# A change to a kernel

A Trainium2 kernel in Tile. Each change is traced through the code before it is run; then its result is given, and at the end why.

## The reference

~~~python
import numpy as np
def setup_inputs():
    batch, seq_len, vocab = 8, 1024, 8192
    logits = np.random.randn(batch, seq_len, vocab).astype(np.float32)
    labels = np.random.randint(0, vocab, (batch, seq_len)).astype(np.int32)
    return {
        "logits": logits,
        "labels": labels,
    }
def reference(logits: np.ndarray, labels: np.ndarray) -> np.ndarray:
    logits_max = np.max(logits, axis=-1, keepdims=True)
    exp_logits = np.exp(logits - logits_max)
    softmax = exp_logits / np.sum(exp_logits, axis=-1, keepdims=True)
    batch, seq_len, vocab = logits.shape
    one_hot = np.zeros_like(logits)
    batch_idx = np.arange(batch)[:, None]
    seq_idx = np.arange(seq_len)[None, :]
    one_hot[batch_idx, seq_idx, labels] = 1.0
    return (softmax - one_hot).astype(np.float32)
import numpy as _np_drawn
_drawn = setup_inputs
def setup_inputs():
    _np_drawn.random.seed(115843249)
    return _drawn()
~~~

## The kernel

This version passes the check below.

~~~python
from contextlib import ExitStack
import concourse.bass as bass
import concourse.tile as tile
from concourse import mybir
from concourse._compat import with_exitstack
P = 128
G = 2
SLOTS = 3
R = SLOTS * G
LAST = 4
@with_exitstack
def kernel_body(
    ctx: ExitStack,
    tc: tile.TileContext,
    logits: bass.AP,
    labels: bass.AP,
    out: bass.AP,
):
    nc = tc.nc
    fp32 = mybir.dt.float32
    i32 = mybir.dt.int32
    i16 = mybir.dt.int16
    Act = mybir.ActivationFunctionType
    Alu = mybir.AluOpType
    x_nv = logits.flatten_outer_dims()
    o_nv = out.flatten_outer_dims()
    N, V = x_nv.shape
    T = N // P
    B = T // G
    lab_bp = labels.rearrange("a b -> (a b)").rearrange("(b q) -> b q", q=G * P)
    x_b = x_nv.rearrange("(b p j) v -> b p j v", p=P, j=G)
    o_b = o_nv.rearrange("(b p j) v -> b p j v", p=P, j=G)
    const = ctx.enter_context(tc.tile_pool(name="const", bufs=1))
    psum = ctx.enter_context(tc.tile_pool(name="psum", bufs=1, space=bass.MemoryType.PSUM))
    X = const.tile([P, SLOTS, G, V], fp32)
    lab_raw = const.tile([B, G * P], labels.dtype)
    lab_f = const.tile([B, G, P], fp32)
    ident = const.tile([B, B], fp32)
    lab = const.tile([P, G, B], fp32)
    m, s, r = (const.tile([P, T], fp32, name=n) for n in ("m", "s", "r"))
    iota = psum.tile([P, V], i16)
    lab_ps = iota[:].bitcast(fp32)[:, :T].rearrange("p (j b) -> p j b", j=G)
    with tc.tile_critical():
        sem = tc.alloc_semaphore
        got = [[sem(f"got{i}{q}") for q in range(2)] for i in range(SLOTS)]
        put = [[sem(f"put{i}{q}") for q in range(2)] for i in range(SLOTS)]
        lab_got, dve, pe, pool = (sem(n) for n in ("lab_got", "dve", "pe", "pool"))
        count = {}
        def run(engine, waits, counter, method, **operands):
            for w in waits[:-1]:
                engine.wait_ge(*w)
            instruction = getattr(engine, method)(**operands)
            for w in waits[-1:]:
                instruction._wait_ge(*w)
            step = 16 if method == "dma_start" else 1
            instruction.then_inc(counter, step)
            count[counter.name] = count.get(counter.name, 0) + step
            return counter, count[counter.name]
        w_raw = run(nc.scalar, [], lab_got, "dma_start", out=lab_raw[:], in_=lab_bp)
        w = run(nc.gpsimd, [], pool, "memset", ap=ident[:], constant=0.0)
        w_ident = run(
            nc.gpsimd, [w], pool, "affine_select",
            out=ident[:], in_=ident[:], compare_op=Alu.not_equal, fill=1.0,
            base=0, pattern=[[-1, B]], channel_multiplier=1,
        )
        made = X[:, SLOTS - 1, G - 1, :].bitcast(i16)[:, :V]
        w_made = run(
            nc.gpsimd, [], pool, "iota", out=made, pattern=[[1, V]], base=0, channel_multiplier=0
        )
        step = mybir.dt.size(labels.dtype) // 4
        lab32 = lab_raw[:].bitcast(i32).rearrange("b (p j s) -> b j p s", j=G, s=step)
        w_lab = run(nc.vector, [w_raw], dve, "tensor_copy", out=lab_f[:], in_=lab32[:, :, :, 0])
        for j in range(G):
            w = run(
                nc.tensor, [w_ident, w_lab], pe, "transpose",
                out=lab_ps[:, j, :], in_=lab_f[:, j, :], identity=ident[:],
            )
        w_turned = run(nc.vector, [w], dve, "tensor_copy", out=lab[:], in_=lab_ps)
        w_iota = run(
            nc.vector, [w_turned, w_made], dve, "tensor_scalar",
            out=iota[:].bitcast(i32), in0=made.bitcast(i32), scalar1=0, scalar2=None, op0=Alu.bitwise_or,
        )
        def per_parity(name):
            return [sem(f"{name}{j}") for j in range(G)]
        max_of, exp_of, inv_of, scl_of, sub_of = map(per_parity, ("max", "exp", "inv", "scl", "sub"))
        def slot(k):
            return X[:, k // G, k % G, :]
        def column(a, k):
            return a[:, k : k + 1]
        def load(t):
            b, j = divmod(t, G)
            k = t % R
            after = [(put[k // G][q], t // R * 16) for q in range(G)] if t >= R else []
            after = after[j : j + 1] or [w_iota] * (t == R - 1)
            run(nc.sync, after, got[k // G][j], "dma_start", out=slot(k), in_=x_b[b, :, j, :])
        def row_max(k, n):
            run(
                nc.vector, [(got[k // G][k % G], n)], max_of[k % G], "tensor_reduce",
                out=column(m, k), in_=slot(k), axis=mybir.AxisListType.X, op=Alu.max, negate=True,
            )
        def row_exp(k, n):
            run(
                nc.scalar, [(max_of[k % G], n)], exp_of[k % G], "activation", out=slot(k),
                in_=slot(k), func=Act.Exp, bias=column(m, k), scale=1.0, accum_out=column(s, k),
            )
        def invert(k, n):
            run(
                nc.vector, [(exp_of[k % G], n)], inv_of[k % G], "reciprocal",
                out=column(r, k), in_=column(s, k),
            )
        def row_scale(k, n, c=slice(0, V)):
            run(
                nc.scalar, [(inv_of[k % G], n)], scl_of[k % G], "activation", out=slot(k)[:, c],
                in_=slot(k)[:, c], func=Act.Copy, bias=0.0, scale=column(r, k),
            )
        def subtract(k, n, label, c=slice(0, V)):
            run(
                nc.vector, [(scl_of[k % G], n)], sub_of[k % G], "scalar_tensor_tensor",
                out=slot(k)[:, c], in0=iota[:, c], scalar=label, in1=slot(k)[:, c],
                op0=Alu.is_equal, op1=Alu.subtract, reverse1=True,
            )
        def store(k, n, target, c=slice(0, V)):
            run(
                nc.scalar, [(sub_of[k % G], n)], put[k // G][k % G], "dma_start",
                out=target[:, c], in_=slot(k)[:, c],
            )
        def counter(engine, first):
            reg = engine.alloc_register(f"from{first}")
            engine.reg_mov(reg, first)
            return reg
        ROUNDS = T // R
        for t in range(T):
            load(t)
        row_max(0, 16)
        row_exp(0, 1)
        done = [counter(nc.vector, q + 1) for q in range(SLOTS)]
        landed = counter(nc.vector, 16)
        with nc.vector.Fori(0, ROUNDS * SLOTS, SLOTS) as b:
            for k in range(R):
                invert(k, done[k // G])
                if k == R - 1:
                    nc.vector.reg_add(landed, landed, 16)
                row_max((k + 1) % R, landed)
                subtract(k, done[k // G], lab[:, k % G, bass.ds(b + k // G, 1)])
            for reg in done:
                nc.vector.reg_add(reg, reg, SLOTS)
        done = [counter(nc.scalar, q + 1) for q in range(SLOTS)]
        with nc.scalar.Fori(0, ROUNDS * SLOTS, SLOTS) as b:
            for k in range(R):
                row_scale(k, done[k // G])
                if k == R - 1:
                    for reg in done[: SLOTS - 1]:
                        nc.scalar.reg_add(reg, reg, SLOTS)
                row_exp((k + 1) % R, done[(k + 1) % R // G])
                target = o_b[bass.ds(b + k // G, 1), :, k % G, :]
                store(k, done[k // G], target.rearrange("o p v -> (o p) v"))
            nc.scalar.reg_add(done[-1], done[-1], SLOTS)
        for t in range(ROUNDS * R, T - 1):
            k, n = t % R, t // G + 1
            invert(k, n)
            row_max(k + 1, 16 * (ROUNDS + 1))
            row_scale(k, n)
            row_exp(k + 1, n + k % G)
            subtract(k, n, lab[:, t % G, t // G : t // G + 1])
            store(k, n, o_b[t // G, :, t % G, :])
        k, n = (T - 1) % R, B
        invert(k, n)
        for q in range(4):
            c = slice(q * V // 4, (q + 1) * V // 4)
            row_scale(k, n, c)
            subtract(k, n + q, lab[:, G - 1, B - 1 : B], c)
        half = V // 2
        store(k, n + 1, o_b[B - 1, :, G - 1, :], slice(0, half))
        store(k, n + 3, o_b[B - 1, :, G - 1, :], slice(half, V))
        stored = {}
        for t in range(T):
            stored[t % R] = stored.get(t % R, 0) + 16
        stored[k] += 16
        for q in sorted(range(R), key=lambda q: (q - k - 1) % R):
            nc.scalar.wait_ge(put[q // G][q % G], stored[q])
_INS = ['logits', 'labels']
_OUTS = [((8, 1024, 8192), 'float32')]
def kernel(**inputs):
    import numpy as _np
    import concourse.bacc as _bacc
    import concourse.tile as _tile
    from concourse import mybir as _mybir
    from concourse.bass_utils import run_bass_kernel_spmd as _run
    nc = _bacc.Bacc("TRN2", target_bir_lowering=False, num_devices=1)
    arrays, args = {}, []
    for name in _INS:
        a = _np.ascontiguousarray(inputs[name])
        if a.dtype.kind in "iu":
            a = a.astype(_np.int64)
        arrays[f"in_{name}_dram"] = a
        args.append(nc.dram_tensor(f"in_{name}_dram", a.shape, _mybir.dt.from_np(a.dtype), kind="ExternalInput").ap())
    for i, (shape, dtype) in enumerate(_OUTS):
        dt = _mybir.dt.from_np(_np.dtype(dtype))
        args.append(nc.dram_tensor(f"out_{i}_dram", shape, dt, kind="ExternalOutput").ap())
    with _tile.TileContext(nc) as tc:
        kernel_body(tc, *args)
    r = _run(nc, [arrays], core_ids=[0])
    got = tuple(r.results[0][f"out_{i}_dram"] for i in range(len(_OUTS)))
    return got[0]
~~~

## The check

Each version is built for the chip and then run in the instruction-level simulator with its race detector on. The run must end, and the outputs must be finite and agree with the reference within bounds. A version can fail by a data race, a semaphore race, a deadlock, NaN or inf, wrong values, a read of memory that it has not written, or a refusal by the build. The simulator fills memory that was never written with NaN and refuses most reads of bytes that still belong to an earlier tile. Tile gives a tile its slot at its first write; tiles of one tag take their slots in the order in which the code first writes them, while other ready work may be reordered; a deadlock over slots is found when the kernel is built.

## Change 1, to the kernel above

~~~diff
--- before.py
+++ after.py
@@ -40,7 +40,7 @@
     m, s, r = (const.tile([P, T], fp32, name=n) for n in ("m", "s", "r"))
     iota = psum.tile([P, V], i16)
     lab_ps = iota[:].bitcast(fp32)[:, :T].rearrange("p (j b) -> p j b", j=G)
-    with tc.tile_critical():
+    with tc.tile_critical() as section:
         sem = tc.alloc_semaphore
         got = [[sem(f"got{i}{q}") for q in range(2)] for i in range(SLOTS)]
         put = [[sem(f"put{i}{q}") for q in range(2)] for i in range(SLOTS)]
@@ -56,7 +56,8 @@
             instruction.then_inc(counter, step)
             count[counter.name] = count.get(counter.name, 0) + step
             return counter, count[counter.name]
-        w_raw = run(nc.scalar, [], lab_got, "dma_start", out=lab_raw[:], in_=lab_bp)
+        run(nc.scalar, [], got[0][0], "dma_start", out=X[:, 0, 0, :], in_=x_b[0, :, 0, :])
+        w_raw = run(nc.sync, [], lab_got, "dma_start", out=lab_raw[:], in_=lab_bp)
         w = run(nc.gpsimd, [], pool, "memset", ap=ident[:], constant=0.0)
         w_ident = run(
             nc.gpsimd, [w], pool, "affine_select",
@@ -129,7 +130,7 @@
             engine.reg_mov(reg, first)
             return reg
         ROUNDS = T // R
-        for t in range(T):
+        for t in range(1, T):
             load(t)
         row_max(0, 16)
         row_exp(0, 1)
@@ -176,8 +177,15 @@
         for t in range(T):
             stored[t % R] = stored.get(t % R, 0) + 16
         stored[k] += 16
-        for q in sorted(range(R), key=lambda q: (q - k - 1) % R):
+        for q in sorted(range(R), key=lambda q: (q - k - 1) % R)[:-1]:
             nc.scalar.wait_ge(put[q // G][q % G], stored[q])
+    last = nc.gpsimd.alloc_register("last")
+    for step in (nc.gpsimd.reg_mov(last, stored[k]), nc.gpsimd.wait_ge(put[k // G][k % G], last)):
+        tc.add_manual_dep(
+            getattr(step, "ins", step), section.name,
+            mybir.DependencyInfo(mybir.DependencyClass.NoSync, mybir.DependencyReason.DATA),
+            reason="the store of the last row ends the program",
+        )
 _INS = ['logits', 'labels']
 _OUTS = [((8, 1024, 8192), 'float32')]
 def kernel(**inputs):
~~~

### Trace

1. The diff, hunk by hunk.
 - `with tc.tile_critical() as section:` binds the section to a name.
 - A new DMA on `nc.scalar` loads `x_b[0, :, 0, :]` into `X[:, 0, 0, :]` and raises `got[0][0]`. The label DMA moves from `nc.scalar` to `nc.sync`, with the same `lab_got`, `lab_raw` and `lab_bp`.
 - `range(T)` becomes `range(1, T)` for the loads, so `load(0)` is no longer emitted.
 - The closing scalar waits drop their last entry.
 - After the section, GpSimd gets `reg_mov(last, stored[k])` and `wait_ge(put[k // G][k % G], last)`, each with a NoSync edge naming `section.name`.

2. Constants. N = 8192, V = 8192, T = 64, B = 32, R = 6, ROUNDS = 10, ROUNDS*R = 60. The tail covers t = 60, 61, 62, then t = 63 with k = 3 and n = 32.

3. Does the new first load write the bytes that `load(0)` wrote? `load(0)` had b = 0, j = 0, k = 0, `after` empty (t < R, and t is not 5), semaphore `got[0][0]`, target `slot(0)` = `X[:, 0, 0, :]`, source `x_b[0, :, 0, :]`. The new line has the same target, source, semaphore and step of 16. Shapes are [128, 8192] fp32 on both sides, legal for a DMA issued from ACT. `got` is created a few lines earlier, and `run` is defined above the call. It is the same transfer on another queue.

4. Can `got[0][0]`, now raised from two queues, let a wait pass early? The second increment is `load(6)` on sync, whose `after` is `[(put[0][0], 16), (put[0][1], 16)][0:1]`, so it waits for `put[0][0] >= 16`.
 That value comes only from the store of row 0, which waits on `sub_of[0]`, behind `scl_of[0]`, `inv_of[0]`, `exp_of[0]`, `max_of[0]`, and finally `row_max(0, 16)` waiting `got[0][0] >= 16`. The full 16 means that the first DMA has landed, as the Trainium skill's DMA page states. So at most one DMA is in flight on that semaphore, and no wait can be filled by a mixture.
 The loop confirms the values: in round 0 at k = 5 `landed` becomes 32 and `row_max(0, 32)` needs loads 0 and 6. After round 9 `landed` is 176 = 11 * 16, matching t = 0, 6, ..., 60. No load is missing or doubled. The same chain orders the two writes of slot 0.

5. Does the sync queue block itself? Its order is now labels, then loads 1 to 63. The first waiting entry is `load(5)`, which waits `w_iota`. `w_iota` needs `w_turned` and `w_made`; the former needs the transposes, which need `w_lab`, which needs `w_raw`. The label DMA has no wait and is issued ahead of `load(5)`, so no cycle forms. Loads 1 to 4 have no wait either.
 `w_raw` is still (`lab_got`, 16), and one DMA alone raises it. The vector cast therefore still reads landed labels.

6. Does the scalar queue change in a harmful way? The new DMA has no wait and comes first, followed by `row_exp(0, 1)`, which waits `max_of[0] >= 1`. Vector's `row_max(0, 16)` comes after its label work. The DMA is issued before scalar stalls, so vector can proceed.

7. Does any early write touch slot 0? `made` is `X[:, 2, 1, :]` as i16, its first 8192 elements, in slot 5. That is disjoint from slot 0, and slot 5's load is still t = 5 with `w_iota`.

8. The closing waits. `sorted(range(R), key=lambda q: (q - k - 1) % R)` with k = 3 gives 4, 5, 0, 1, 2, 3. `[:-1]` drops q = 3 alone. The scalar engine still waits for slots 4, 5, 0, 1, 2. Slot 3's counter is `put[1][1]`. Its rows are t = 3, 9, ..., 63, which is 11, giving 176, and `stored[k] += 16` makes 192 for the split store.

9. Is 192 reached, and only by everything? Ten loop stores at k = 3 give 160 (t = 3 to 57). Row 63 is stored twice, `n + 1` and `n + 3`, giving 32. The tail loop covers k = 0, 1, 2 and adds nothing there. The total is exactly 192, so `wait_ge(..., 192)` passes only once all have landed, whichever half finishes first. `k` is still 3 after the section: the loop uses `q`, and the lambda's parameter is also `q`.

10. Names after the section. `step` is rebound by the `for`, after its last use in `lab32`; inside `run` it is a separate local. `stored`, `put` and `k` live in the function, so they remain visible.

11. Can the GpSimd wait be placed before the section and hang? Were it ahead of GpSimd's `memset`, `affine_select` and `iota`, `w_ident` and `w_made` would never come. The edge `tc.add_manual_dep(step, section.name, NoSync, ...)` has the later instruction first and its predecessor's name second, and is given to both instructions. So both follow the section in GpSimd's stream. GpSimd's section work is short, so it then sits in the wait without blocking another engine, as nothing later in the section needs it.
 Between the two, `reg_mov` is written first on the same engine and feeds `last`; nothing in the code pulls the wait ahead of it. A register as a wait value is already used, for example by `invert(k, done[k // G])`.

12. Does the program end before the last store lands? Scalar no longer waits for `put[1][1]`, but GpSimd does, and the kernel's closing drain and all-engine barrier cannot complete until GpSimd arrives. The output is complete, and any closing semaphore clear behind that barrier follows the increments. Whether a section's exit itself resets its semaphores, or whether `section` carries a `name`, is not shown in the printed lines; the Trainium skill does not say.

13. Does dropping scalar's wait expose a buffer? Slot 3 is read by the last stores, and no later instruction writes it or any other tile.

14. Weighing. No data or semaphore race, value error or unwritten read was found. The riskiest new access is the final wait outside the section on `put[1][1]`; the exact count of 192 and the two manual edges close it. The remaining doubt is the builder's handling of `section.name` and of a section semaphore used afterwards, which would show as a refusal or a hang. The forecast is a pass.

Verdict before the run: it passes the check (chance of passing: 80 in 100).

### Result

The version passed the check.

## Why change 1 passed

A near version read memory that it had not written, or went out of bounds:

~~~text
RuntimeError: Attempt to read data for sbuf tensor X_55 (id: 7) accessed memory that's potentially conflicting with
  - X_56 (line 36, id: 8)
~~~

From that version to this one:

~~~diff
--- before.py
+++ after.py
@@ -31,10 +31,7 @@
     x_b = x_nv.rearrange("(b p j) v -> b p j v", p=P, j=G)
     o_b = o_nv.rearrange("(b p j) v -> b p j v", p=P, j=G)
-    X_at = -(-nc.sbuf_base // 32) * 32
-    ctx.enter_context(nc.sbuf_tensor("rows", [P, SLOTS, G, V], fp32))
-    X = nc.alloc_sbuf_tensor_at("X", [P, SLOTS, G, V], fp32, offset=X_at)
-    row_0 = nc.alloc_sbuf_tensor_at("X", [P, V], fp32, offset=X_at)
     const = ctx.enter_context(tc.tile_pool(name="const", bufs=1))
     psum = ctx.enter_context(tc.tile_pool(name="psum", bufs=1, space=bass.MemoryType.PSUM))
+    X = const.tile([P, SLOTS, G, V], fp32)
     lab_raw = const.tile([B, G * P], labels.dtype)
     lab_f = const.tile([B, G, P], fp32)
@@ -44,10 +41,7 @@
     iota = psum.tile([P, V], i16)
     lab_ps = iota[:].bitcast(fp32)[:, :T].rearrange("p (j b) -> p j b", j=G)
-    sem = tc.alloc_semaphore
-    got = [[sem(f"got{i}{q}") for q in range(2)] for i in range(SLOTS)]
-    first = nc.scalar.dma_start(out=row_0[:], in_=x_b[0, :, 0, :])
-    first.then_inc(got[0][0], 16)
-    tc.no_tile_sem_insts.add(first.ins.name)
     with tc.tile_critical() as section:
+        sem = tc.alloc_semaphore
+        got = [[sem(f"got{i}{q}") for q in range(2)] for i in range(SLOTS)]
         put = [[sem(f"put{i}{q}") for q in range(2)] for i in range(SLOTS)]
         lab_got, dve, pe, pool = (sem(n) for n in ("lab_got", "dve", "pe", "pool"))
@@ -63,4 +57,5 @@
             count[counter.name] = count.get(counter.name, 0) + step
             return counter, count[counter.name]
+        run(nc.scalar, [], got[0][0], "dma_start", out=X[:, 0, 0, :], in_=x_b[0, :, 0, :])
         w_raw = run(nc.sync, [], lab_got, "dma_start", out=lab_raw[:], in_=lab_bp)
         w = run(nc.gpsimd, [], pool, "memset", ap=ident[:], constant=0.0)
@@ -190,5 +185,5 @@
             getattr(step, "ins", step), section.name,
             mybir.DependencyInfo(mybir.DependencyClass.NoSync, mybir.DependencyReason.DATA),
-            reason="the last row's store ends the program",
+            reason="the store of the last row ends the program",
         )
 _INS = ['logits', 'labels']
~~~

The weakest place is the first load, taken off the sync queue. It holds because `out=X[:, 0, 0, :]` names the one tile that `slot(0)` later reads, inside the section, and because `row_max(0, 16)` waits on `got[0][0]` for the full 16. The next increment, `load(6)`, waits for `put[0][0]` at 16, which lies behind that read. The skill's DMA page supplies the rule that the full 16 means the data has landed.

In the near version the same bytes had two owners. `X` and `row_0` were both placed by `alloc_sbuf_tensor_at("X", ..., offset=X_at)`, and the DMA wrote `row_0[:]`. The message refuses a read of `X_55` that may conflict with `X_56`. The message gives line 36 for `X_56`, which by the diff's hunk header is the line of `row_0` in the near version, so `X_55` is the `X` one line above. The read is likely the first `row_max`; the message does not name the instruction. The deciding rule comes from the message and the stated check: most reads through one tensor of bytes belonging to another are refused, and a semaphore wait does not help such a read. Here `X = const.tile(...)` leaves one owner. Whether the near version would harm a chip: not run.

At the other end, `put[1][1]` reaches 11 * 16 + 16 = 192 only when every slot 3 store has landed.

The trace in hindsight. The forecast was right. Steps 3 and 4 decided it: same tile slice and source, and one DMA at a time on `got[0][0]`; the counts 32, 176, 160 and 192 recount correctly. Step 11 rests on a guess: "the later instruction first and its predecessor's name second" is not stated by the printed code, and the pass is only consistent with it. Step 12 left open `section.name` and use of a section's semaphore after it; the pass shows that the build accepts both and the run ends. Step 14 ranked the closing wait as riskiest, whereas the near version's failure was a read of the bytes that the first load writes through a second tensor, which step 3 had closed for this version.

To carry over. When a first load is moved to another queue or place, check that it writes through the same tensor object that later code reads, and that its semaphore has no second DMA in flight together with it, unless the wait takes the total of both.
